# A change to a kernel

A Trainium2 kernel in raw Bass. Each change is traced through the code before it is run; then its result is given, and at the end why.

## The inputs

From the reference program:

~~~python
D_MODEL = 1024
BATCH = 1
SEQ = 512
DEPTH = 2
GRID_W = 64
CHUNK = 128
EPS = 1e-6
MIX_WIDTH = D_MODEL
RET_HEADS = 8
RET_DH = (MIX_WIDTH // 2) // RET_HEADS
RET_WIDTH = RET_HEADS * RET_DH
ROPE_BASE = 10000.0
NA_HEADS = 8
NA_DH = (MIX_WIDTH // 2) // NA_HEADS
NA_WIDTH = NA_HEADS * NA_DH
NA_WIN_R = 8
NA_WIN_C = 16
NA_QBLK = 16
AB_IN_DIM = 4 * RET_WIDTH + 3 * NA_WIDTH
SSD_INNER = 2 * D_MODEL
SSD_HEADDIM = 64
SSD_HEADS = SSD_INNER // SSD_HEADDIM
SSD_GROUPS = 4
SSD_HPG = SSD_HEADS // SSD_GROUPS
SSD_STATE = 128
SSD_CONV = 5
SSD_XBC = SSD_INNER + 2 * SSD_GROUPS * SSD_STATE
SSD_IN_DIM = SSD_INNER + SSD_XBC + 2 * SSD_HEADS
FFN_DIM = 2816
FFN_CONV = 3
N_EVEN = (DEPTH + 1) // 2
N_ODD = DEPTH // 2
CHUNK_2 = 64
N_MIXERS = 4
N_A = len(range(0, DEPTH, N_MIXERS))
N_B = len(range(1, DEPTH, N_MIXERS))
N_C = len(range(2, DEPTH, N_MIXERS))
N_D = len(range(3, DEPTH, N_MIXERS))
Q_BLOCK = 128
MLA_HEADS = 16
MLA_NOPE = 64
MLA_ROPE = 32
MLA_V = 64
def setup_inputs(seed=0):
    out = dict(first_inputs(seed))
    for name, value in second_inputs(seed + 1).items():
        if name != "x":
            out[name + "_2"] = value
    return out
def setup_inputs(seed=0):
    import zlib
    import numpy as np
    out = dict(_drawn_inputs(seed))
    spreads = {}
    factors = {'c_conv_b': 2.952,
     'norm_mix_2': 6.07,
     'norm_ffn_2': 3.682,
     'mla_q_norm_2': 8.0,
     'mla_kv_norm_2': 8.0,
     'mla_q_gain_2': 8.0,
     'mla_k_gain_2': 8.0,
     'mlstm_head_norm_2': 8.0}
    for name, (base, spread) in spreads.items():
        noise = np.random.default_rng([zlib.crc32(name.encode()), seed]).standard_normal(out[name].shape)
        drawn = base * np.exp(spread * noise) if base else spread * noise
        out[name] = __import__('jax').numpy.asarray(drawn.astype(out[name].dtype))
    for name, factor in factors.items():
        out[name] = (out[name] * factor).astype(out[name].dtype)
    return out
~~~

## The kernel

This version passes the check below. Parts that the changes do not touch are left out, as marked.

~~~python
import math
from contextlib import ExitStack
import numpy as np
import concourse.bass as bass
from concourse import mybir
F32 = mybir.dt.float32
F32R = mybir.dt.float32r
ALU = mybir.AluOpType
ACT = mybir.ActivationFunctionType
AX = mybir.AxisListType
P = 128
SEQ = 512
DM = 1024
KT = DM // P
NT = SEQ // P
EPS = 1e-6
HD = 64
BLOCK = 8 * P
RET_HEADS = 8
NA_HEADS = 8
GRID_W = 64
ROWS = SEQ // GRID_W
WIN_R, WIN_C, QBLK = 8, 16, 16
# ... lines 24 to 26 left out
MLA_HEADS, MLA_QK, MLA_NOPE, MLA_ROPE = 16, 96, 64, 32
# ... lines 28 to 37 left out
NEG = -1e30
# ... lines 39 to 42 left out
FIRST = {}
_at = 0
for _name, _n in STREAM:
    FIRST[_name] = _at
# ... lines 47 to 58 left out
TABLES = {"base": [("ident", P), ("ones", P)],
# ... lines 60 to 62 left out
TABLE_WORDS = {k: sum(n for _, n in v) for k, v in TABLES.items()}
RPB_READ = 48 * 15
# ... lines 65 to 97 left out
class At:
    def __init__(self, base, r=None, step=4):
        self.base, self.r, self.step = base, r, step
    def __add__(self, k):
        return At(self.base + k, self.r, self.step)
    def half(self):
        return At(self.base // 2, self.r, self.step // 2)
    def quarter(self):
        return At(self.base // 4, self.r, self.step // 4)
    def value(self, mult=1, plus=0):
        b = self.base * mult + plus
        return b if self.r is None else self.r * (self.step * mult) + b
def tiles(eng, lo, hi, group=4):
# ... lines 111 to 118 left out
def build(nc, A, stop=None):
    with ExitStack() as ctx:
        sems = {}
        def sem(name):
            if name not in sems:
                sems[name] = ctx.enter_context(nc.semaphore(name))
            return sems[name]
# ... lines 126 to 128 left out
        def place(name, n, dt=F32, at=None):
            if at is None:
                at = top[0]
                top[0] += (n + 7) // 8 * 8
            assert at + n <= words, (name, at, n, words)
            return nc.alloc_sbuf_tensor_at(name, [P, n], dt, offset=base_byte + 4 * at), at
        xT, _ = place("xT", KT * SEQ)
        wraw, w_at = place("wraw", 4 * BLOCK)
        wlo, _ = place("wlo", 4 * BLOCK, F32R, at=w_at)
        whi, _ = place("whi", 4 * BLOCK, F32R)
        hnhi, hn_at = place("hnhi", KT * SEQ, F32R)
        hnlo, _ = place("hnlo", KT * SEQ, F32R)
        ahi, a_at = place("ahi", 2 * SEQ, F32R)
        alo, _ = place("alo", 2 * SEQ, F32R)
        mT, m_at = place("mT", KT * SEQ)
        rstd, _ = place("rstd", SEQ)
        sq, sq_at = place("sq", 2 * SEQ)
        cols, _ = place("cols", NCOLS)
        base_t, _ = place("base_t", TABLE_WORDS["base"])
        stats, _ = place("stats", 32)
        arena_n = words - top[0]
        arena, arena_at = place("arena", arena_n)
        over_hn, _ = place("over_hn", 2 * KT * SEQ, at=hn_at)
        cq_parts, _ = place("cq_parts", 6 * SEQ, F32R, at=m_at)
        over_a, _ = place("over_a", 4 * SEQ, at=a_at)
        quarter_lo, _ = place("quarter_lo", 7 * QUARTER, F32R, at=arena_at + MLP_TILES * SEQ + 4 * 2 * QUARTER)
        odd_lo, _ = place("odd_lo", QUARTER, F32R, at=sq_at + QUARTER)
        tok_hi, _ = place("tok_hi", 4 * 2 * QUARTER, F32R, at=arena_at + MLP_TILES * SEQ)
        tok_lo, _ = place("tok_lo", 4 * 2 * QUARTER, F32R, at=m_at)
        ident, ones = base_t[:, 0:P], base_t[:, P:2 * P]
        bank = [ctx.enter_context(nc.psum_tensor(f"bank{i}", [P, SEQ], F32)) for i in range(8)]
        def tile(m, lo=0, hi=P):
            if isinstance(m, At):
                if m.r is None:
# ... lines 163 to 166 left out
        def col(name, i=0, lo=0, hi=P):
            if isinstance(i, At):
                if i.r is not None:
                    return cols[lo:hi, bass.ds(i.value(1, COL[name]), 1)]
                i = i.base
            return cols[lo:hi, COL[name] + i:COL[name] + i + 1]
        def xt(m):
            return xT[:, m * SEQ:(m + 1) * SEQ]
        def mt(m):
            return mT[:, m * SEQ:(m + 1) * SEQ]
# ... lines 177 to 194 left out
        def ordered(name):
            steps = [0]
            def step(eng, instruction):
                steps[0] += 1
                instruction.then_inc(sem(name), 1)
                eng.wait_ge(sem(name), steps[0])
            return step
        act_order, dve_order = ordered("act_order"), ordered("dve_order")
        def extra(b):
            return 5 * PAIRS * sum(b >= FIRST[f"mlp_down{f}"] for f in range(2))
# ... lines 205 to 214 left out
                sp.wait_ge(sem("w_used"), i.value(1, -3))
# ... lines 216 to 230 left out
                    sp.wait_ge(sem("w_used"), i.value(1, -3))
# ... lines 232 to 240 left out
                    sp.wait_ge(sem("w_used"), i.value(1, extra(rest) - 3))
# ... lines 242 to 278 left out
        def act_split(act, i):
            if i.base >= NBLOCKS:
                return
            slot = i.base % 4
            act.wait_ge(sem(f"w_loaded{slot}"), i.quarter().value(16, 16))
            act.activation(whi[:, slot * BLOCK:(slot + 1) * BLOCK], wraw[:, slot * BLOCK:(slot + 1) * BLOCK],
                           ACT.Copy).then_inc(sem("w_hi"), 1)
        def act_split_quarter(act, i, q):
            at = i % 4 * BLOCK + q * 2 * P
            act.wait_ge(sem(f"w_loaded{i % 4}"), i // 4 * 16 + 16)
            ins = act.activation(whi[:, at:at + 2 * P], wraw[:, at:at + 2 * P], ACT.Copy)
            if q == 3:
                ins.then_inc(sem("w_hi"), 1)
        def dve_split_quarter(dve, i, q):
            at = i % 4 * BLOCK + q * 2 * P
            dve.wait_ge(sem("w_hi"), i + 1)
            ins = dve.tensor_tensor(wlo[:, at:at + 2 * P], wraw[:, at:at + 2 * P], whi[:, at:at + 2 * P], ALU.subtract)
            if q == 3:
                ins.then_inc(sem("w_lo"), 1)
        def dve_split(dve, i):
            if i.base >= NBLOCKS:
                return
            slot = i.base % 4
            dve.wait_ge(sem("w_hi"), i.value(1, 1 + extra(i.base)))
            dve.tensor_tensor(low_home(i), wraw[:, slot * BLOCK:(slot + 1) * BLOCK],
                              whi[:, slot * BLOCK:(slot + 1) * BLOCK], ALU.subtract).then_inc(sem("w_lo"), 1)
        def dve_split_half(dve, i, part):
            at = i.base % 4 * BLOCK + part * (BLOCK // 2)
            dve.wait_ge(sem("w_hi"), i.base + 1)
            ins = dve.tensor_tensor(wlo[:, at:at + BLOCK // 2], wraw[:, at:at + BLOCK // 2], whi[:, at:at + BLOCK // 2],
                                    ALU.subtract)
            if part:
                ins.then_inc(sem("w_lo"), 1)
        def low_home(i):
# ... lines 313 to 316 left out
            at = i.base % 4 * BLOCK
            return wlo[:, at:at + BLOCK]
        def w_parts(i, c, n=P):
            at = (i.base % 4) * BLOCK + c
            return whi[:, at:at + n], low_home(i)[:, c:c + n]
        def three(pe, out, w, a, start, stop):
            (wh, wl), (ah, al) = w, a
            pe.matmul(out, wh, ah, start=start, stop=False)
            pe.matmul(out, wh, al, start=False, stop=False)
            return pe.matmul(out, wl, ah, start=False, stop=stop)
        def hn_parts(k):
            return hnhi[:, k * SEQ:(k + 1) * SEQ], hnlo[:, k * SEQ:(k + 1) * SEQ]
        def act_exp_ln(act):
            act.preload_act_table_set("natural_log_exp_and_others")
        UP_OF = ["ab_in", "up0", "c_in", "up1", "mla_d", "mlp_up0", "ml_in", "mlp_up1"]
# ... lines 332 to 337 stand in the diff
        X_PIECES = (0, 2, 4)
        def act_norm(act, n):
            g, g0 = NORM_G[n]
            for m in range(KT):
                if n == 0:
                    if m == 0:
                        act.wait_ge(sem("moved0"), 32)
# ... lines 345 to 362 stand in the diff
                    act_split(act, At(FIRST[UP_OF[n]] + 2))
        def act_square(act, m):
# ... lines 365 to 371 stand in the diff
            for m in range(lo, hi):
                dve.wait_ge(sem("norm_sq"), 8 * n + m + 1)
                ins = dve.tensor_tensor(mt(0), mt(0), mt(m), ALU.add)
                if m < KT - 1:
                    dve_order(dve, ins)
                else:
                    ins.then_inc(sem("norm_added"), 1)
        def pe_norm_sum(pe, n):
            if n == 0:
                pe.wait_ge(sem("base_loaded"), 32)
            pe.wait_ge(sem("norm_added"), n + 1)
            pe.matmul(bank[4][:, :], ones, mt(0), start=True, stop=True).then_inc(sem("norm_sum"), 1)
# ... lines 384 to 422 left out
        def dve_scaled(dve, name, m, norm, out, done, scale=None, view=None, hi=P):
            wait_up(dve, name, m)
            if m.base == 0:
                dve.wait_ge(sem("norm_rstd"), norm + 1)
            src, by = bank[m.base % 4][0:hi, :], rstd[0:hi, :]
            if view:
                src, by = src.rearrange(view, r=ROWS), by.rearrange(view, r=ROWS)
            if scale is None:
                dve.tensor_tensor(out, src, by, ALU.mult).then_inc(sem(done), 1)
            else:
                dve.scalar_tensor_tensor(out=out, in0=src, scalar=scale, in1=by, op0=ALU.mult, op1=ALU.mult)\
                    .then_inc(sem(done), 1)
# ... lines 435 to 441 stand in the diff
            for lo, hi, read, more in segments:
                if more == TOKENS:
                    pe_tokens(pe, name, lo, read)
                    continue
                for m in tiles(pe, max(lo, first), hi):
                    i = m + b0
                    pe.wait_ge(sem("w_lo"), i.value(1, 1 + extra(b0)))
                    if read:
# ... lines 450 to 456 stand in the diff
                        between(pe, m.base)
        def pe_up_first(pe, b0, norm, lags):
            def weights(b):
                pe.wait_ge(sem("w_lo"), b0 + b + 1 + extra(b0))
            for s in range(KT + max(lags[-1], 1)):
                for b, lag in enumerate(lags):
                    if lag:
                        continue
                    if s < KT:
# ... lines 466 to 472 stand in the diff
                for b, lag in enumerate(lags):
                    k = s - max(lag, 1)
# ... lines 475 to 492 stand in the diff
                b = FIRST[name] + lo + i
                pe.wait_ge(sem("w_lo"), b + 1 + extra(FIRST[name]))
                for t in range(NT):
# ... lines 496 to 503 left out
                mm.then_inc(sem("w_used"), 1)
# ... lines 505 to 520 left out
        def wait_up(eng, name, m):
            eng.wait_ge(sem("w_used"), m.value(1, FIRST[name] + 1 + extra(FIRST[name])))
        def act_high(act, name, k):
            src, ready, _ = MIXERS[name]
            ready(act, k)
            if k.base >= 2:
                act.wait_ge(sem("w_used"), k.value(1, FIRST[name] - 1 + extra(FIRST[name])))
            c = (k.base % 2) * SEQ
            act.activation(ahi[:, c:c + SEQ], src(k), ACT.Copy).then_inc(sem("a_hi"), 1)
        def dve_low_part(dve, name, k):
            dve.wait_ge(sem("a_hi"), k.value(1, A0[name] + 1))
            c = (k.base % 2) * SEQ
            dve.tensor_tensor(alo[:, c:c + SEQ], MIXERS[name][0](k), ahi[:, c:c + SEQ], ALU.subtract).then_inc(sem("a_lo"), 1)
        def split_at(name, K, k):
            return k.r is not None or {"c_out": 2, "ml_out": 1}.get(name, 0) <= k.base < K - 1
        def act_down(act, name, K, begun):
            b0 = FIRST[name]
# ... lines 538 to 543 left out
        def dve_down(dve, name, K, begun):
            b0 = FIRST[name]
            for lo, hi in ((0, 4), (4, K - 2), (K - 2, K)):
                for k in tiles(dve, lo, hi):
# ... lines 548 to 551 left out
                    if split_at(name, K, k):
                        dve_split(dve, k + (b0 + 2))
                    if name == "ml_out" and k.r is None and k.base in (1, 3):
                        dve_ml_gate(dve, 2 + k.base // 3)
        def pe_down(pe, name, K, d, free):
            b0 = FIRST[name]
            order = BANKS_FREED.get(name, (4, 5, 6, 7, 0, 1, 2, 3))
            def part(k, m):
# ... lines 560 to 566 stand in the diff
                    pe.wait_ge(sem("w_lo"), k.value(1, b0 + 1 + extra(b0)))
                    for m in order if lo == 0 else range(KT):
                        if lo == 0:
# ... lines 570 to 590 stand in the diff
                    pe_ssd_total(pe, 3)
                if name == "ml_out" and (k, lo) == (1, 0):
                    pe_ml_total(pe, 3)
                pe_row(pe, name, k, lo, hi)
        def pe_row(pe, name, k, lo, hi):
            if lo == 0:
                pe.wait_ge(sem("a_lo"), A0[name] + k + 1)
                pe.wait_ge(sem("w_lo"), FIRST[name] + k + 1 + extra(FIRST[name]))
            for m in BANKS_FREED[name][lo:hi]:
                if k == 0:
                    MIXERS[name][2](pe, m)
                mm = pe_product(pe, name, At(k), m)
            if hi == KT:
                mm.then_inc(sem("w_used"), 1)
        def pe_product(pe, name, k, m):
            c = (k.base % 2) * SEQ
            return three(pe, bank[m][:, :], w_parts(k + FIRST[name], m * P), (ahi[:, c:c + SEQ], alo[:, c:c + SEQ]),
# ... lines 608 to 685 stand in the diff
                    wait_down(dve, name, K, d, m)
                    dve.tensor_tensor(xt(m), xt(m), bank[m][:, :], ALU.add).then_inc(sem("x_ready"), 1)
                if m >= 1 and d < 7:
                    dve_low(dve, d + 1, m - 1)
                if m == 3:
                    dve_split(dve, At(FIRST[name] + K + 1))
        D_OF = {"ab_out": (0, 8), "down0": (1, 22), "c_out": (2, 16), "down1": (3, 22),
                "mla_o": (4, 8), "mlp_down0": (5, 32), "ml_out": (6, 8), "mlp_down1": (7, 32)}
        A0 = {}
        taken = 0
        for name_, (_, k_) in D_OF.items():
# ... lines 697 to 704 left out
        def act_ffn_up(act, f):
            b0 = FIRST[f"up{f}"]
            for lo, hi in ((0, 4), (4, 40), (40, 44)):
                for m in tiles(act, lo, hi):
# ... lines 709 to 714 left out
                    if m.base >= 4:
                        act.wait_ge(sem("ffn_hidden"), m.half().value(1, 22 * f - 1))
                    act.activation(cbuf(m), ubuf(m), ACT.Identity, bias=col("fb", m + 44 * f),
                                   scale=col("fw", m + (132 * f + 44))).then_inc(sem("ffn_center"), 1)
# ... lines 719 to 721 left out
        def dve_ffn_up(dve, f):
            b0 = FIRST[f"up{f}"]
            for lo, hi in ((0, 4), (4, 40), (40, 44)):
                for m in tiles(dve, lo, hi):
# ... lines 726 to 738 left out
                    dve.scalar_tensor_tensor(out=c[:, 1:SEQ], in0=u[:, 0:SEQ - 1], scalar=col("fw", m + 132 * f),
                                             in1=c[:, 1:SEQ], op0=ALU.mult, op1=ALU.add).then_inc(sem("ffn_left"), 1)
# ... lines 741 to 778 left out
        def summed(f, what, n=None):
# ... lines 780 to 787 left out
        HALF_N = SEQ // 2
# ... lines 789 to 818 left out
                sp.wait_ge(sem("w_lo"), i - 3 + extra(i))
# ... lines 820 to 822 left out
                sp.wait_ge(sem("w_lo"), max(split(f, q, n) for q in ("a11", "a12", "a22")))
# ... lines 824 to 831 left out
            pool.wait_ge(sem("w_used"), used(f, "a11", PAIRS - 1))
# ... lines 833 to 847 left out
            def high(q, n):
                if n == 0 or (q, n) == ("a22", 1):
                    act.wait_ge(sem("w_used"), plain_used(f, {"a11": 4, "s1": 4, "a12": 5, "s2": 5, "s3": 2, "s4": 2, "a22": 3}[q]))
                else:
                    act.wait_ge(sem("w_used"), used(f, q, n - 2 if q == "a22" else n - 1))
                if q in SUM_AT:
                    act.wait_ge(sem("sum_dve"), summed(f, q, n))
                    src = sum_raw(q)
                else:
                    wait_block(act, f, n, q == "a22")
                    src = block_raw(f, n, q)
                act.activation(quarter_hi(f, q, n), src, ACT.Copy).then_inc(sem("w_hi"), 1)
            def copy_z(n):
                act.wait_ge(sem("w_used"), used(f, "a11", n))
# ... lines 862 to 870 left out
                act.wait_ge(sem("w_used"), used(f, "s4", n))
                act.activation(pair_tile(n, 0, 1), pair_bank(n, "w"), ACT.Relu).then_inc(sem("mlp_relu"), 1)
            def relu_x(n):
                act.wait_ge(sem("w_used"), used(f, "a12", n))
                act.activation(pair_tile(n, 0, 0), pair_bank(n, "x"), ACT.Relu)
            def relu_z(n):
                act.wait_ge(sem("w_used"), used(f, "a22", n))
                act.activation(pair_tile(n, 1, 0), pair_bank(n, "z"), ACT.Relu).then_inc(sem("mlp_relu"), 1)
            def copy_w(n):
                act.wait_ge(sem("w_used"), used(f, "s1", n))
# ... lines 881 to 934 left out
            act.wait_ge(sem("w_lo"), split(f, "s4", PAIRS - 1))
            act_high(act, f"mlp_down{f}", At(0))
            act_high(act, f"mlp_down{f}", At(1))
            act.wait_ge(sem("w_used"), used(f, "s2", PAIRS - 1))
# ... lines 939 to 944 left out
            act.wait_ge(sem("w_used"), used(f, "a22", PAIRS - 1))
# ... lines 946 to 977 left out
                    dve.wait_ge(sem("w_lo"), split(f, q, n - 1))
# ... lines 979 to 983 left out
            def low(q, n):
                dve.wait_ge(sem("w_hi"), split(f, q, n))
                src = sum_raw(q) if q in SUM_AT else block_raw(f, n, q)
                dve.tensor_tensor(quarter_low(q, n), src, quarter_hi(f, q, n), ALU.subtract).then_inc(sem("w_lo"), 1)
            def sum_w(n):
                dve.wait_ge(sem("w_used"), used(f, "s2", n))
# ... lines 990 to 992 left out
                dve.wait_ge(sem("w_used"), used(f, "s3", n))
# ... lines 994 to 1054 left out
                pe.wait_ge(sem("w_lo"), split(f, q, n))
# ... lines 1056 to 1072 left out
                mm.then_inc(sem("w_used"), 1)
# ... lines 1074 to 1140 left out
        def pe_softmax(pe, n0, items, soft, turned, turn_banks, first, before, hook, begun, part=None, turn_ahead=False):
# ... lines 1142 to 1198 left out
                                       scale=items[n]["scale"][e], accum_out=stat(1, n, e)).then_inc(sem("item_exp"), 1)
                hook(act, n)
        def dve_softmax(dve, n0, items, soft, ready, hook, part=None):
# ... lines 1202 to 1342 left out
        def rows(h):
            return (h % 2) * HD, (h % 2) * HD + HD
# ... lines 1345 to 1385 left out
            dve.wait_ge(sem("base_loaded"), 32)
# ... lines 1387 to 1401 left out
                act.wait_ge(sem("w_used"), FIRST["ab_in"] + 28)
# ... lines 1403 to 1509 left out
            pool.wait_ge(sem("w_used"), FIRST["ab_in"] + 28)
# ... lines 1511 to 1528 left out
            def between(pe, m):
                if m == 4:
                    pe_columns(pe, 0, bank[5])
# ... lines 1532 to 1551 left out
            def ready(dve, n):
                dve.wait_ge(sem("na_table"), 6 * (n // 4) + 6)
                if n == 1:
                    dve.wait_ge(sem("ret_valued"), 15)
# ... lines 1556 to 1631 left out
            def between(pe, m):
                pe_dt(pe, {6: 0, 8: 1, 12: 2}.get(m))
                if m >= 21:
                    pe_turn(pe, 0, m - 21)
# ... lines 1636 to 1704 left out
            dve.wait_ge(sem("w_used"), Z0 + j + 1)
# ... lines 1706 to 1787 left out
            def added(j):
                pool.wait_ge(sem("group_sq"), j + 1)
                if j % 4 >= 2:
                    pool.wait_ge(sem("squares_added"), j // 4 * 3 + j % 4 - 1)
                if j % 4:
                    pool.tensor_tensor(ssd_squares(1), ssd_squares(1), ssd_squares(0), ALU.add).then_inc(sem("squares_added"), 1)
# ... lines 1794 to 1846 left out
                    pe.wait_ge(sem("w_lo"), Z0 + j + 1)
# ... lines 1848 to 1852 left out
                    mm.then_inc(sem("w_used"), 1)
# ... lines 1854 to 1880 left out
            def square(j):
                act.wait_ge(sem("ssd_gated"), j + 1)
                if j % 4 == 1:
                    act.wait_ge(sem("group_sum"), j // 4)
                elif j:
                    act.wait_ge(sem("squares_added"), j // 4 * 3 + max(j % 4 - 1, 0))
                act.activation(ssd_squares(j), tile(XC + j), ACT.Square).then_inc(sem("group_sq"), 1)
# ... lines 1888 to 2017 left out
        RMS = [(0, 3, "qn", Q_RANK), (3, 5, "kvn", KV_RANK)]
# ... lines 2019 to 2070 left out
                dve.wait_ge(sem("w_used"), FIRST["mla_d"] + 6)
# ... lines 2072 to 2096 left out
            def between(pe, m):
                if m == 3:
                    pe_latent_sums(pe, 0)
# ... lines 2100 to 2112 left out
                eng.wait_ge(sem("w_used"), PROJ[i][0] + 1)
# ... lines 2114 to 2128 left out
                pe.wait_ge(sem("w_lo"), b + 1)
# ... lines 2130 to 2142 left out
                mm.then_inc(sem("w_used" if LAST[i] else "proj_done"), 1)
# ... lines 2144 to 2280 left out
        MLA_ITEMS = [mla_item(n) for n in range(32)]
# ... lines 2282 to 2371 left out
                                   scale=MLA_ITEMS[m]["scale"][e], accum_out=mla_stat(1, m, e)).then_inc(sem("item_exp"), 1)
# ... lines 2373 to 2477 left out
            def between(pe, m):
                pe_ml_gates(pe, {5: 0, 6: 1, 8: 2}.get(m))
                if m == 4:
                    pe_columns(pe, 6, bank[7][:, 256:260])
# ... lines 2482 to 2610 left out
                    pe.wait_ge(sem("w_lo"), i + 1 + extra(i))
# ... lines 2612 to 2615 left out
                    mm.then_inc(sem("w_used"), 1)
# ... lines 2617 to 2657 left out
            def root(h):
                act.wait_ge(sem("group_sum"), h + 1 + 4)
                act_rsqrt(act, ml_bank(h, 2)[:, :], ml_r(h), 1.0 / 256, EPS, "group_rstd")
# ... lines 2661 to 2762 left out
        def ml_ready(eng, k):
            eng.wait_ge(sem("ml_out"), k.value(1, 1))
# ... lines 2765 to 2777 left out
        def hidden(kind, base):
            def ready(eng, k):
                eng.wait_ge(sem(kind), k.value(1, base + 1))
# ... lines 2781 to 2791 left out
        MIXERS = {"ab_out": (ab_src, ab_ready, ab_free), "c_out": (ssd_src, ssd_ready, ssd_free),
# ... lines 2793 to 2799 left out
        POST = {0: ("mix_post", 0), 1: ("ffn_post", 0), 2: ("mix_post", 8), 3: ("ffn_post", 8)}
# ... lines 2801 to 2805 left out
            return 2
        def act_out(act, name):
            d, K = D_OF[name]
# ... lines 2809 to 2821 stand in the diff
            d, K = D_OF[name]
            pe_down(pe, name, K, d, MIXERS[name][2])
        block = ctx.enter_context(nc.Block())
        @block.sync
        def _(sp):
# ... lines 2827 to 2834 left out
            load_x(2)
            sp.dma_start(base_t[:, :], A["t_base"]).then_inc(sem("base_loaded"), 16)
# ... lines 2837 to 2843 stand in the diff
        def _(pool):
            for v, c in CONSTS.items():
# ... lines 2846 to 2848 left out
            pool.dma_start(arena[:, AB_T["blk64"]:AB_T["blk64"] + TABLE_WORDS["ab"]], A["t_ab"])\
                .then_inc(sem("tables_loaded"), 16)
# ... lines 2851 to 2864 stand in the diff
            pool_pairs(pool, 0)
            pool.wait_ge(sem("w_used"), used(0, "a22", PAIRS - 1))
            pool.dma_start(arena[:, ML_T["stepF"]:ML_T["stepF"] + TABLE_WORDS["step"]], A["t_step"])\
# ... lines 2868 to 2871 left out
        def _(act):
            act.dma_start(cols[:, 0:KT], A["cols"][:, 0:KT]).then_inc(sem("moved0"), 16)
            act_exp_ln(act)
            act.wait_ge(sem("consts"), 3)
            act_split(act, At(0))
            act_norm(act, 0)
            act_ab_up(act)
            act_ab(act)
            act_out(act, "ab_out")
            act_ffn_up(act, 0)
            act_exp_ln(act)
            act_out(act, "down0")
# ... lines 2884 to 2900 left out
        def _(dve):
# ... lines 2902 to 3029 left out
    rows = [rpb.reshape(NA_HEADS, -1)[:, s:s + RPB_READ] for s in (15 * (15 - c) + 7 - r for c in range(QBLK) for r in range(ROWS))]
# ... lines 3031 to 3046 left out
~~~

## The check

Each version is built for the chip and then run in the instruction-level simulator with its race detector on. The run must end, and the outputs must be finite and agree with the reference within bounds. A version can fail by a data race, a semaphore race, a deadlock, NaN or inf, wrong values, a read of memory that it has not written, or a refusal by the build. The simulator fills memory that was never written with NaN and refuses most reads of bytes that still belong to an earlier tile.

## Change 1, to the kernel above

~~~diff
--- before.py
+++ after.py
@@ -332,6 +332,7 @@
         NORM_G = [("mix_pre", 0), ("ffn_pre", 0), ("mix_pre", 8), ("ffn_pre", 8),
                   ("mix2", 0), ("ffn2", 0), ("mix2", 8), ("ffn2", 8)]
         POSTED = (1, 2, 3, 4)
+        ROWS_BEFORE = (0, 8, 24, 40, 56, 72, 80, 88)
         def act_rsqrt(act, src, dst, scale, eps, done, lo=0, hi=P, power=-0.5):
             act_order(act, act.activation(dst, src, ACT.Ln, bias=const(eps, lo, hi), scale=scale))
             act.activation(dst, dst, ACT.Exp, scale=power).then_inc(sem(done), 1)
@@ -345,18 +346,8 @@
                     elif m in X_PIECES:
                         act.wait_ge(sem(f"moved{X_PIECES.index(m)}"), 16)
                 else:
-                    if n in POSTED and m == 0:
-                        act.wait_ge(sem("post_unit"), 10 * n - 8)
-                        act.activation(hn_parts(0)[0][:, 0:HALF], xt(0)[:, 0:HALF], ACT.Copy, scale=col(g, g0))
-                    act.wait_ge(sem("x_ready"), 8 * (n - 1) + m + 1)
-                if n in POSTED and m == 0:
-                    act.activation(hn_parts(0)[0][:, HALF:SEQ], xt(0)[:, HALF:SEQ], ACT.Copy, scale=col(g, g0))\
-                        .then_inc(sem("norm_hi"), 1)
-                    act_square(act, 0)
-                    continue
+                    act.wait_ge(sem("x_ready"), 8 * (n - 5) + m + 1)
                 act.activation(hn_parts(m)[0], xt(m), ACT.Copy, scale=col(g, g0 + m)).then_inc(sem("norm_hi"), 1)
-                if n in POSTED:
-                    act_square(act, m)
                 if n == 0 and m == 1 or n > 4 and m == 2:
                     act_split(act, At(FIRST[UP_OF[n]] + 1))
                 if m == 5 and n > 4:
@@ -365,7 +356,7 @@
             act.activation(mt(m), xt(m), ACT.Square).then_inc(sem("norm_sq"), 1)
         def dve_low(dve, n, m):
             g, g0 = NORM_G[n]
-            dve.wait_ge(sem("norm_hi"), 8 * n + m + 1)
+            dve.wait_ge(sem("norm_hi"), ROWS_BEFORE[n] + m + 1)
             dve.scalar_tensor_tensor(out=hn_parts(m)[1], in0=xt(m), scalar=col(g, g0 + m), in1=hn_parts(m)[0],
                                      op0=ALU.mult, op1=ALU.subtract).then_inc(sem("hn_ready"), 1)
         def dve_norm_sum(dve, n, lo, hi):
@@ -435,7 +426,10 @@
         def pe_up(pe, name, norm, segments, between=None):
             b0 = FIRST[name]
             first = 3 if norm in POSTED else 2
-            pe_up_first(pe, b0, norm, (0, 0, 1) if norm in POSTED else (0, 3) if norm else (0, 2))
+            if norm in POSTED:
+                pe_up_halves(pe, b0, norm)
+            else:
+                pe_up_first(pe, b0, norm, (0, 3) if norm else (0, 2))
             if between:
                 for m in range(first):
                     between(pe, m)
@@ -450,7 +444,7 @@
                         pe.wait_ge(sem(read), m.value(1, more))
                     for k in range(KT):
                         mm = three(pe, bank[m.base % 4][:, :], w_parts(i, k * P), hn_parts(k), k == 0, k == KT - 1)
-                        if m.r is None and m.base == first and k == (1 if norm in POSTED else 3):
+                        if m.r is None and m.base == first and k == (4 if norm in POSTED else 3):
                             pe_norm_sum(pe, norm)
                     mm.then_inc(sem("w_used"), 1)
                     if between and m.r is None:
@@ -466,7 +460,7 @@
                         if s == 0:
                             weights(b)
                         if b == 0:
-                            pe.wait_ge(sem("norm_hi"), 8 * norm + s + 1)
+                            pe.wait_ge(sem("norm_hi"), ROWS_BEFORE[norm] + s + 1)
                         (wh, wl), high = w_parts(At(b0 + b), s * P), hn_parts(s)[0]
                         pe.matmul(bank[b][:, :], wh, high, start=s == 0, stop=False)
                         pe.matmul(bank[b][:, :], wl, high, start=False, stop=False)
@@ -475,18 +469,55 @@
                     if not 0 <= k < KT:
                         continue
                     if b == 0:
-                        pe.wait_ge(sem("hn_ready"), 8 * norm + k + 1)
+                        pe.wait_ge(sem("hn_ready"), ROWS_BEFORE[norm] + k + 1)
                     if lag:
                         if k == 0:
                             weights(b)
-                            if norm in POSTED:
-                                pe.wait_ge(sem("post_unit"), 10 * norm - 7 + b)
                         mm = three(pe, bank[b][:, :], w_parts(At(b0 + b), k * P), hn_parts(k), k == 0, k == KT - 1)
                     else:
                         mm = pe.matmul(bank[b][:, :], w_parts(At(b0 + b), k * P)[0], hn_parts(k)[1], start=False,
                                        stop=k == KT - 1)
                     if k == KT - 1:
                         mm.then_inc(sem("w_used"), 1)
+        LAG = 4
+        def pe_up_halves(pe, b0, norm):
+            d = norm - 1
+            def term(b, k, c, w, a, stop=False):
+                return pe.matmul(bank[b][:, c:c + HALF], w_parts(At(b0 + b), k * P)[w], hn_parts(k)[a][:, c:c + HALF],
+                                 start=k == 0 and w == 0 and a == 0, stop=stop)
+            def begin(b, i):
+                if i == 0:
+                    pe.wait_ge(sem("w_lo"), b0 + b + 1 + extra(b0))
+                pe.wait_ge(sem("post_unit"), 16 * d + 8 * i + b + 1)
+                pe.wait_ge(sem("post_sq"), squared(d, "raw", b))
+            for i, c in enumerate(HALVES):
+                for s in range(KT + LAG):
+                    if s < KT:
+                        pe.wait_ge(sem("norm_hi"), ROWS_BEFORE[norm] + 8 * i + s + 1)
+                        for b in range(2):
+                            if s == 0:
+                                begin(b, i)
+                            term(b, s, c, 0, 0)
+                            term(b, s, c, 1, 0)
+                    k = s - 1
+                    if 0 <= k < KT:
+                        pe.wait_ge(sem("hn_ready"), ROWS_BEFORE[norm] + 8 * i + k + 1)
+                        for b in range(2):
+                            mm = term(b, k, c, 0, 1, k == KT - 1)
+                            if i and k == KT - 1:
+                                mm.then_inc(sem("w_used"), 1)
+                    k = s - LAG
+                    if k >= 0:
+                        if k == 0:
+                            begin(2, i)
+                        if i == 0 and k == SUM_AT_ROW:
+                            pe_post_sum(pe, d, 1)
+                        term(2, k, c, 0, 0)
+                        term(2, k, c, 0, 1)
+                        mm = term(2, k, c, 1, 0, k == KT - 1)
+                if i:
+                    mm.then_inc(sem("w_used"), 1)
+        SUM_AT_ROW = 5
         TOKENS = "tokens"
         def pe_tokens(pe, name, lo, read):
             for i in range(4):
@@ -560,7 +591,7 @@
                 return pe_product(pe, name, k, m)
             if name in FIRST_ROWS:
                 pe_down_first(pe, name)
-            last = K - 1 if d < 4 else K - 2
+            last = K - 2
             for lo, hi in ((2, last),) if name in FIRST_ROWS else ((0, 1), (1, last)):
                 for k in tiles(pe, lo, hi):
                     pe.wait_ge(sem("a_lo"), k.value(1, A0[name] + 1))
@@ -570,21 +601,51 @@
                             free(pe, m)
                         mm = part(k, m)
                     mm.then_inc(sem("w_used"), 1)
-            skew = K - 1 - last
-            for s in range(KT + 2 * skew):
-                if s in (0, 2 * skew):
+            if d < 4:
+                pe_down_halves(pe, name, K, d)
+                return
+            for s in range(KT + 2):
+                if s in (0, 2):
                     k = last + (s > 0)
                     pe.wait_ge(sem("a_lo"), A0[name] + k + 1)
                     pe.wait_ge(sem("w_lo"), b0 + k + 1 + extra(b0))
-                if skew and s < KT:
+                if s < KT:
                     mm = part(At(K - 2), s)
                     if s == KT - 1:
                         mm.then_inc(sem("w_used"), 1)
-                if s >= 2 * skew:
-                    m = s - 2 * skew
+                if s >= 2:
+                    m = s - 2
                     part(At(K - 1), m).then_inc(sem("down_done" if m < KT - 1 else "w_used"), 1)
-            if d < 4:
-                pe_post(pe, d)
+        def pe_down_halves(pe, name, K, d):
+            b0 = FIRST[name]
+            def ready(k):
+                pe.wait_ge(sem("a_lo"), A0[name] + k + 1)
+                pe.wait_ge(sem("w_lo"), b0 + k + 1 + extra(b0))
+            def half(k, m, c, stop=False):
+                a = k % 2 * SEQ + c
+                out, (wh, wl) = bank[m][:, c:c + HALF], w_parts(At(b0 + k), m * P)
+                pe.matmul(out, wh, ahi[:, a:a + HALF], start=False, stop=False, skip_group_check=bool(c))
+                pe.matmul(out, wh, alo[:, a:a + HALF], start=False, stop=False, skip_group_check=bool(c))
+                return pe.matmul(out, wl, ahi[:, a:a + HALF], start=False, stop=stop, skip_group_check=bool(c))
+            ready(K - 2)
+            for m in range(KT):
+                if m < 4:
+                    pe_product(pe, name, At(K - 2), m)
+                else:
+                    half(K - 2, m, 0)
+            ready(K - 1)
+            for m in range(KT):
+                half(K - 1, m, 0, True).then_inc(sem("down_done"), 1)
+            for m in range(4, KT):
+                pe.wait_ge(sem("post_sq"), squared(d, 0, m))
+                mm = half(K - 2, m, HALF)
+            mm.then_inc(sem("w_used"), 1)
+            for m in range(KT):
+                if m == 0:
+                    pe.wait_ge(sem("post_added"), added(d, "scaled"))
+                if m == 3:
+                    pe_post_sum(pe, d, 0)
+                half(K - 1, m, HALF, True).then_inc(sem("down_done" if m < KT - 1 else "w_used"), 1)
         def pe_down_first(pe, name):
             for k, lo, hi in FIRST_ROWS[name]:
                 if name == "c_out" and (k, lo) == (1, 2):
@@ -608,78 +669,170 @@
                          k.r is None and k.base == 0, k.r is None and k.base == D_OF[name][1] - 1)
         def wait_down(eng, name, K, d, m):
             if m < KT - 1:
-                eng.wait_ge(sem("down_done"), 7 * d + m + 1)
+                eng.wait_ge(sem("down_done"), 60 + 7 * (d - 4) + m + 1)
             else:
                 eng.wait_ge(sem("w_used"), FIRST[name] + K + extra(FIRST[name]))
         HALF = SEQ // 2
         HALVES = (0, HALF)
-        def post_squares(c):
-            return bank[c // HALF][:, c:c + HALF]
-        def post_sq(m):
-            return over_hn[:, m * SEQ:(m + 1) * SEQ]
+        SUM_BANKS = (0, 3)
+        def post_sum(i):
+            return bank[SUM_BANKS[i]][:, 0:HALF]
+        def post_sq(m, c):
+            return over_hn[:, m * SEQ + c:m * SEQ + c + HALF]
+        def post_parts(c):
+            return hn_parts(7)[1][:, c:c + HALF], hn_parts(6)[1][:, c:c + HALF]
+        def round_ones():
+            return hn_parts(5)[1][:, HALF:HALF + P]
+        X_BY_DVE = (0, 1, 4)
+        def x_added(d, i, m):
+            if m in X_BY_DVE:
+                return sem("x_dve"), len(X_BY_DVE) * (2 * d + i) + X_BY_DVE.index(m) + 1
+            return sem("x_pool"), (KT - len(X_BY_DVE)) * (2 * d + i) + m - sum(j < m for j in X_BY_DVE) + 1
+        def wait_half(eng, name, K, d, i, m):
+            if i and m == KT - 1:
+                eng.wait_ge(sem("w_used"), FIRST[name] + K + extra(FIRST[name]))
+            else:
+                eng.wait_ge(sem("down_done"), 15 * d + 8 * i + m + 1)
+        SQUARES = ([(0, m) for m in range(KT)] + [(1, 0), ("raw", 0), (0, "sum"), (1, 1), ("raw", 1), (1, 2), ("raw", 2)]
+                   + [(1, m) for m in range(3, KT)] + [(1, "sum")])
+        def squared(d, i, m):
+            return len(SQUARES) * d + SQUARES.index((i, m)) + 1
+        ADDED = {"scaled": 1, ("sum", 0): 2, ("low", 0): 3, ("sum", 1): 4, ("low", 1): 5}
+        def added(d, what):
+            return len(ADDED) * d + ADDED[what]
+        def post_gain(d, m):
+            return POST[d][0], POST[d][1] + m
         def act_post(act, name, K, d):
-            act_split(act, At(FIRST[name] + K + 1))
+            g, g0 = NORM_G[d + 1]
+            nxt = FIRST[name] + K
+            def square(i, m):
+                c = HALVES[i]
+                wait_half(act, name, K, d, i, m)
+                act.activation(post_sq(m, c), bank[m][:, c:c + HALF], ACT.Square).then_inc(sem("post_sq"), 1)
+            def raw(m):
+                act.activation(mt(m)[:, HALF:SEQ], bank[m][:, HALF:SEQ], ACT.Copy, scale=col(*post_gain(d, m)))\
+                    .then_inc(sem("post_sq"), 1)
+            def sum_high(i):
+                act.wait_ge(sem("post_added"), added(d, ("sum", i)))
+                act.activation(post_parts(HALVES[i])[0], post_sq(0, HALVES[i]), ACT.Copy).then_inc(sem("post_sq"), 1)
+            def root(i):
+                act.wait_ge(sem("post_sum"), 2 * d + i + 1)
+                act_rsqrt(act, post_sum(i), rstd[:, HALVES[i]:HALVES[i] + HALF], 1.0 / DM, EPS, "post_rstd")
+            def high(i, m):
+                c = HALVES[i]
+                act.wait_ge(*x_added(d, i, m))
+                act.activation(hn_parts(m)[0][:, c:c + HALF], xt(m)[:, c:c + HALF], ACT.Copy, scale=col(g, g0 + m))\
+                    .then_inc(sem("norm_hi"), 1)
+            act_split(act, At(nxt + 1))
+            act.activation(round_ones(), ones, ACT.Copy)
             for m in range(KT):
-                wait_down(act, name, K, d, m)
-                act.activation(post_sq(m), bank[m][:, :], ACT.Square).then_inc(sem("post_sq"), 1)
-            act_split(act, At(FIRST[name] + K + 2))
-            for c in HALVES:
-                act.wait_ge(sem("post_sum"), 2 * d + (1 if c == 0 else 2))
-                act_rsqrt(act, post_squares(c), rstd[:, c:c + HALF], 1.0 / DM, EPS, "post_rstd")
-        def pe_post(pe, d):
-            for c in HALVES:
-                pe.wait_ge(sem("post_scaled"), 2 * d + (2 if c else 1))
-                for m in (KT - 2, 0, KT - 1):
-                    if m == 0:
-                        pe.wait_ge(sem("post_added"), d + 1)
-                    else:
-                        pe.wait_ge(sem("post_sq"), 8 * d + m + 1)
-                    mm = pe.matmul(post_squares(c), ones, post_sq(m)[:, c:c + HALF], start=m == KT - 2, stop=m == KT - 1)
-                mm.then_inc(sem("post_sum"), 1)
-            pe.wait_ge(sem("post_rstd"), 2 * d + 1)
-            pe_busy(pe, bank[0], 5)
-        def pe_busy(pe, out, n):
-            for _ in range(n):
-                pe.matmul(out[:, 0:2 * P], ones, base_t[:, 0:2 * P], start=True, stop=True)
-        def dve_post(dve, name, K, d, g, g0):
-            dve_split(dve, At(FIRST[name] + K + 1))
-            dve.wait_ge(sem("post_sq"), 8 * d + 1)
-            dve.tensor_scalar(mt(0), bank[0][:, :], col(g, g0), None, ALU.mult).then_inc(sem("post_scaled"), 1)
-            dve.wait_ge(sem("post_scaled"), 2 * d + 1)
-            for m in range(1, KT - 2):
-                dve.wait_ge(sem("post_sq"), 8 * d + m + 1)
-                ins = dve.tensor_tensor(post_sq(0), post_sq(0), post_sq(m), ALU.add)
-                if m < KT - 3:
+                square(0, m)
+            square(1, 0)
+            raw(0)
+            sum_high(0)
+            square(1, 1)
+            raw(1)
+            square(1, 2)
+            raw(2)
+            root(0)
+            for m in range(3, KT):
+                square(1, m)
+                if m == 5:
+                    high(0, 0)
+                if m == 6:
+                    high(0, 1)
+            act_split(act, At(nxt + 2))
+            for m in range(2, KT):
+                high(0, m)
+            sum_high(1)
+            root(1)
+            for m in range(KT):
+                high(1, m)
+                act_square(act, m)
+        def pe_post_sum(pe, d, i):
+            pe.wait_ge(sem("post_added"), added(d, ("low", i)))
+            if i:
+                pe.wait_ge(sem("post_unit"), 16 * d + SUM_BANKS[1] + 1)
+            else:
+                pe.wait_ge(sem("post_sq"), squared(d, "raw", 0))
+            high, low = post_parts(HALVES[i])
+            pe.matmul(post_sum(i), round_ones(), high, start=True, stop=False)
+            pe.matmul(post_sum(i), round_ones(), low, start=False, stop=True).then_inc(sem("post_sum"), 1)
+        def dve_post(dve, name, K, d):
+            n = d + 1
+            g, g0 = POST[d]
+            ng, ng0 = NORM_G[n]
+            def add(i, m):
+                c = HALVES[i]
+                dve.wait_ge(sem("post_sq"), squared(d, i, m))
+                ins = dve.tensor_tensor(post_sq(0, c), post_sq(0, c), post_sq(m, c), ALU.add)
+                if m < KT - 1:
                     dve_order(dve, ins)
                 else:
                     ins.then_inc(sem("post_added"), 1)
-            dve.tensor_scalar(mt(1), bank[1][:, :], col(g, g0 + 1), None, ALU.mult).then_inc(sem("post_scaled"), 1)
-            dve_split_half(dve, At(FIRST[name] + K + 2), 0)
+            def sum_low(i):
+                high, low = post_parts(HALVES[i])
+                dve.wait_ge(sem("post_sq"), squared(d, i, "sum"))
+                dve.tensor_tensor(low, post_sq(0, HALVES[i]), high, ALU.subtract).then_inc(sem("post_added"), 1)
+            def unit(i, m):
+                c = HALVES[i]
+                y, by = mt(m)[:, c:c + HALF], rstd[:, c:c + HALF]
+                if m == 0:
+                    dve.wait_ge(sem("post_rstd"), 2 * d + i + 1)
+                if i == 0:
+                    dve.wait_ge(sem("post_sq"), squared(d, "raw" if m < 3 else 1, m))
+                if m == 0 and i == 0:
+                    dve.wait_ge(sem("post_added"), added(d, "scaled"))
+                if m == 0 or i and m < 3:
+                    dve.tensor_tensor(y, y, by, ALU.mult).then_inc(sem("post_unit"), 1)
+                else:
+                    dve.scalar_tensor_tensor(out=y, in0=bank[m][:, c:c + HALF], scalar=col(g, g0 + m), in1=by,
+                                             op0=ALU.mult, op1=ALU.mult).then_inc(sem("post_unit"), 1)
+            def x_add(i, m):
+                c = HALVES[i]
+                dve.wait_ge(sem("post_unit"), 16 * d + 8 * i + m + 1)
+                dve.tensor_tensor(xt(m)[:, c:c + HALF], xt(m)[:, c:c + HALF], mt(m)[:, c:c + HALF], ALU.add)\
+                    .then_inc(x_added(d, i, m)[0], 1)
+            def low(i, m):
+                c = HALVES[i]
+                dve.wait_ge(sem("norm_hi"), ROWS_BEFORE[n] + 8 * i + m + 1)
+                dve.scalar_tensor_tensor(out=hn_parts(m)[1][:, c:c + HALF], in0=xt(m)[:, c:c + HALF], scalar=col(ng, ng0 + m),
+                                         in1=hn_parts(m)[0][:, c:c + HALF], op0=ALU.mult, op1=ALU.subtract)\
+                    .then_inc(sem("hn_ready"), 1)
+            def rows(i, lag, after):
+                for m in range(KT + lag):
+                    if m < KT:
+                        unit(i, m)
+                        if m in X_BY_DVE:
+                            x_add(i, m)
+                    if m >= lag:
+                        low(i, m - lag)
+                    after(m)
+            def between(m):
+                if m == 3:
+                    dve_split(dve, At(FIRST[name] + K + 2))
+                if m >= 7:
+                    add(1, m - 4)
+            dve_split(dve, At(FIRST[name] + K + 1))
+            dve.wait_ge(sem("post_sq"), squared(d, 0, 0))
+            dve.tensor_scalar(mt(0)[:, 0:HALF], bank[0][:, 0:HALF], col(g, g0), None, ALU.mult).then_inc(sem("post_added"), 1)
+            for m in range(1, KT):
+                add(0, m)
+            sum_low(0)
+            add(1, 1)
+            add(1, 2)
+            rows(0, 2, between)
+            add(1, 6)
+            add(1, 7)
+            sum_low(1)
+            rows(1, 2, lambda m: None)
+        def pool_post(pool, d):
             for i, c in enumerate(HALVES):
-                dve.wait_ge(sem("post_rstd"), 2 * d + i + 1)
-                y, x = mt(0)[:, c:c + HALF], xt(0)[:, c:c + HALF]
-                dve.tensor_tensor(y, y, rstd[:, c:c + HALF], ALU.mult).then_inc(sem("post_unit"), 1)
-                dve.wait_ge(sem("post_unit"), 10 * d + 2 * i + 1)
-                dve.tensor_tensor(x, x, y, ALU.add).then_inc(sem("x_ready" if i else "post_unit"), 1)
-                if i == 0:
-                    dve_split_half(dve, At(FIRST[name] + K + 2), 1)
-            dve.wait_ge(sem("post_scaled"), 2 * d + 2)
-            dve.tensor_tensor(mt(1), mt(1), rstd[:, :], ALU.mult).then_inc(sem("post_unit"), 1)
-            dve.wait_ge(sem("post_unit"), 10 * d + 4)
-            dve.tensor_tensor(xt(1), xt(1), mt(1), ALU.add).then_inc(sem("x_ready"), 1)
-            for m in range(2, KT + 2):
-                if m == 3:
-                    dve.wait_ge(sem("post_unit"), 10 * d + 5)
-                    dve.tensor_tensor(xt(2), xt(2), mt(2), ALU.add).then_inc(sem("x_ready"), 1)
-                if m < KT:
-                    dve.scalar_tensor_tensor(out=mt(m), in0=bank[m][:, :], scalar=col(g, g0 + m), in1=rstd[:, :],
-                                             op0=ALU.mult, op1=ALU.mult).then_inc(sem("post_unit"), 1)
-                dve_low(dve, d + 1, m - 2)
-        def pool_post(pool, d):
-            pool.wait_ge(sem("x_ready"), 8 * d + 3)
-            for m in range(3, KT):
-                pool.wait_ge(sem("post_unit"), 10 * d + m + 3)
-                pool.tensor_tensor(xt(m), xt(m), mt(m), ALU.add).then_inc(sem("x_ready"), 1)
+                for m in range(KT):
+                    if m not in X_BY_DVE:
+                        pool.wait_ge(sem("post_unit"), 16 * d + 8 * i + m + 1)
+                        pool.tensor_tensor(xt(m)[:, c:c + HALF], xt(m)[:, c:c + HALF], mt(m)[:, c:c + HALF], ALU.add)\
+                            .then_inc(x_added(d, i, m)[0], 1)
         def dve_add(dve, name, K, d):
             for m in range(KT + 1):
                 if m < KT:
@@ -2809,13 +2962,13 @@
             act_down(act, name, K, begun(name))
             if d < 4:
                 act_post(act, name, K, d)
-            if d < 7:
+            elif d < 7:
                 act_norm(act, d + 1)
         def dve_out(dve, name):
             d, K = D_OF[name]
             dve_down(dve, name, K, begun(name))
             if d < 4:
-                dve_post(dve, name, K, d, *POST[d])
+                dve_post(dve, name, K, d)
             else:
                 dve_add(dve, name, K, d)
         def pe_out(pe, name):
@@ -2837,7 +2990,7 @@
             sp.dma_start(cols[:, KT:NCOLS], A["cols"][:, KT:NCOLS]).then_inc(sem("base_loaded"), 16)
             sp_stream(sp)
             for m in range(KT):
-                sp.wait_ge(sem("x_ready"), 56 + m + 1)
+                sp.wait_ge(sem("x_ready"), 24 + m + 1)
                 sp.dma_start(A["out"][m * P:(m + 1) * P, :], xt(m)).then_inc(sem("out_stored"), 16)
             sp.wait_ge(sem("out_stored"), 16 * KT)
         @block.gpsimd
@@ -2851,14 +3004,12 @@
             pool.dma_start(arena[:, NA_BIAS:NA_BIAS + NA_HEADS * RPB_READ], A["rpb"]).then_inc(sem("side_loaded"), 16)
             pool_na_tables(pool)
             pool_post(pool, 0)
-            pool.wait_ge(sem("x_ready"), 8)
             pool.dma_start(arena[:, SSD_T["stepF"]:SSD_T["stepF"] + TABLE_WORDS["step"]], A["t_step"])\
                 .then_inc(sem("tables_loaded"), 16)
             pool_post(pool, 1)
             pool_decays(pool)
             pool_post(pool, 2)
             pool_post(pool, 3)
-            pool.wait_ge(sem("x_ready"), 24)
             pool.dma_start(arena[:, MLA_T["mmask"]:MLA_T["mmask"] + TABLE_WORDS["mla"]], A["t_mla"])\
                 .then_inc(sem("tables_loaded"), 16)
             pool_mla(pool)
~~~

### Trace

1. Hunks in order.
- `ROWS_BEFORE`: new bases for `norm_hi` and `hn_ready`.
- `act_norm`: posted branch removed; `x_ready` base `8 * (n - 5)`.
- `dve_low`, `pe_up_first`: use `ROWS_BEFORE`; `post_unit` wait removed.
- `pe_up`: calls `pe_up_halves`; `pe_norm_sum` at k == 4.
- `pe_up_halves`: banks 0 to 2 by halves; `post_unit`, `post_sq`, `w_used`.
- `pe_down`, `pe_down_halves`: last two rows by halves; `down_done`, `skip_group_check`; `pe_busy` removed.
- `wait_down`: base 60.
- `post_sum` in banks 0 and 3; `post_parts`, `round_ones` in `hnlo`; `x_dve`, `x_pool`.
- `act_post`, `pe_post_sum`, `dve_post`, `pool_post` rewritten.
- `act_out` uses `elif`; store waits `24 + m + 1`; two Pool `x_ready` waits removed.

2. Counts. `norm_hi`: 8 for norm 0, 16 each for norms 1 to 4, giving 8, 24, 40, 56, 72, then 80, 88: matches. `down_done`: 8 + 7 = 15 per d, 60 after d = 3. `x_ready` now comes from `dve_add` only: n = 5 waits 1 to 8, d = 7 gives 25 to 32. `post_unit` is 16 per d. ScalarE's `post_sq` order is (0,0..7), (1,0), raw0, sum0, (1,1), raw1, (1,2), raw2, (1,3..7), sum1: 21 entries, as in `SQUARES`. `post_added` order scaled, sum0, low0, sum1, low1 matches `ADDED`. `between` at m = 7, 8, 9 adds rows 3, 4, 5, so all of rows 1 to 7 are summed. `x_added` for m = 2, 3, 5, 6, 7 gives 1 to 5. `w_used` gets two increments for two rows and three for three blocks.

3. Is there a cycle? PE at second-half m == 3 needs low0, which needs ScalarE `sum_high(0)`, which follows `square(1, 0)` (`down_done` 9, given at m == 0) and VectorE sum0. All are earlier. `root(0)` follows squares (1,1), (1,2), given at m = 1, 2. VectorE `unit(0, m)` needs square (1,m); ScalarE `high(0, 0)` after square (1,5) needs only `unit(0, 0)`, and `high(0, 1)` follows (1,6). VectorE order is unit 0, 1, 2, low 0, unit 3, low 1, unit 4; `low(0, 1)` needs (1,6), which depends on PE alone. `pe_post_sum(d, 1)` at s = 9 needs low1, after `rows(0)`, `add(1, 7)` and `sum_high(1)`; none needs later PE work. `dve_split(K + 2)` at m == 3 needs ScalarE's split after square (1,7), not behind `high(0, 2)`. The graph is acyclic.

4. PSUM engine pairs in the down phase. For banks 4 to 7, `half(K - 2, m, HALF)` waits `squared(d, 0, m)`. For banks 0 to 3, `half(K - 1, m, HALF)` follows the wait for `squared(d, 0, 7)`, and ScalarE's count covers squares 0 to 3. VectorE's read of bank 0 follows `squared(d, 0, 0)`, and PE waits "scaled" before writing bank 0; `square(1, 0)` follows that write. `unit(0, m)` reads bank m after raw or square (1,m), ScalarE's last read there. `post_sum(0)` waits raw0; `root(0)` reads bank 0 while `unit(0, 0)` uses SBUF only. These pairs are ordered.

5. PSUM in the up phase. `begin(0, 0)` waits `post_unit` 1, which follows `post_rstd`, so `root(0)` is done with bank 0. Banks 1, 2: `post_unit` 2, 3 plus raw. In half 1, `unit(1, m<3)` reads SBUF. `post_sum(1)` in bank 3 overwrites columns 0:256 after `post_unit` 4; `unit(1, 3)` reads columns 256:512 after `post_rstd`, so after both the matmul and `root(1)`. Tile m = 3 then writes bank 3 after PE's wait on `hn_ready` for half 1 row 7, emitted after `unit(1, 7)`. `pe_norm_sum` on bank 4 is covered likewise. No collision arises.

6. Written-bits. The Trainium skill, "PSUM — Partial Sum Buffer", states that a first matmul clears the bits of the whole bank, data kept. In `term`, start is set at k = 0 of each half; the half-0 group of each bank stops (s = 8 for banks 0, 1; s = 11 for bank 2) before half 1 starts, so finished data survive. `post_sum(0)` starts in bank 0 after its last write at m == 0; `post_sum(1)` starts in bank 3 after all of its down writes. Down halves never start. Half 0 stops and half 1 continues with `skip_group_check`; the same page says the last flag changes nothing. Sums are intact.

7. SBUF aliases. `over_hn` words 0 to 4095 are `hnhi`, so `post_sq(m, c)` shares bytes with `hn_parts(m)[0]`. `high(0, m)` overwrites `post_sq(m, 0)`: read by `add(0, m)` and `sum_low(0)`, both before `unit(0, m)` through `post_sum` and `post_rstd`. Half 1 is the same through `root(1)`. `post_parts(0)` is `hnlo` rows 7, 6, columns 0:256; `low(0, 7)` and `low(0, 6)` overwrite them after `post_rstd`, hence after PE's read. `round_ones` is `hnlo` row 5, columns 256:384; `low(1, 5)` follows `root(1)`, after the second sum. `round_ones` has no increment of its own; `square(0, 0)` follows it on ScalarE, and PE reaches it through low0, which rests on later `post_sq` counts. The skill's PSUM page calls the ScalarE queue strict FIFO; the write and PE's read are on different engines with a semaphore chain from a later ScalarE instruction. All these operands are F32R SBUF, written under the name read.

8. `mT`. `raw(m)` writes columns 256:512 of rows 0 to 2 after `wait_half(1, m)`, a `down_done` past `a_lo` for the last row, so mixer reads of `mT` are over. `unit(1, m<3)` reads them after `post_rstd`, later on ScalarE than raw. `unit(0, 0)` waits "scaled". `act_square(m)` overwrites the full `mt(m)`: `high(1, m)` waited for the half-1 add, and `high(0, m)` earlier for the half-0 add. It reads full `xt(m)` under the same waits. `low(i, m)` reads Pool's `xt` through `norm_hi`. `post_sq(0, c)` chain: `dve_order` on each add but the last, which `sum_high` waits for; `sum_low` waits on the "sum" entry. Ordered throughout.

9. `rstd`. `root(i)` writes halves; the later norm write follows `norm_sum`, after `norm_sq`, after `high(1, m)`, after `unit(1, m)`. The previous readers in `dve_scaled` precede the down phase.

10. Removed Pool waits. Previously `x_ready` 8 was Pool's own increment. Now the table DMA into `arena` follows `pool_post`, whose waits on `post_unit` up to 16 imply that `ab_out` finished on PE and that VectorE's mixer reads are done. The DMA does not touch `xt` or `mt`, and Pool's adds do not touch `arena`. The wait at 24 was already passed. The table positions are left out.

11. Semaphore increments. `post_sq` comes from ScalarE only, `post_added` and `post_unit` from VectorE, `down_done` from PE; `x_dve` and `x_pool` are split by engine. `w_used`: PE only, with matmuls completing in order per the Trainium skill, "TensorE: Matmul & The Clock Gate". The callers of `dve_norm_sum` are left out. Extra bank use in `between` hooks (bank 5, `pe_dt`) runs after `pe_up_halves`, so after all `unit` reads.

12. Weighing. Counts agree, no cycle appears, and each bank and alias hand-over has a chain. The riskiest new access is `post_sum(1)` starting in bank 3 while its second half is still unread by VectorE; it is closed by `pe.wait_ge(sem("post_unit"), 16 * d + SUM_BANKS[1] + 1)` and by `post_rstd` before `unit(1, 3)`. Residual risk lies in `round_ones` ordering and the group check. The version is expected to pass.

Verdict before the run: it passes the check (chance of passing: 66 in 100).

### Result

The version passed the check. It also gave the right result on a Trainium2 chip.

## Why change 1 passed

A near version read memory that it had not written, or went out of bounds:

~~~text
RuntimeError: Attempt to read data for sbuf tensor base_t_61 (id: 18) accessed memory that's potentially conflicting with
  - round_ones_68 (line 134, 
~~~

From that version to this one:

~~~diff
--- before.py
+++ after.py
@@ -145,5 +145,5 @@
         sq, sq_at = place("sq", 2 * SEQ)
         cols, _ = place("cols", NCOLS)
-        base_t, base_at = place("base_t", TABLE_WORDS["base"])
+        base_t, _ = place("base_t", TABLE_WORDS["base"])
         stats, _ = place("stats", 32)
         arena_n = words - top[0]
@@ -153,5 +153,4 @@
         over_a, _ = place("over_a", 4 * SEQ, at=a_at)
         quarter_lo, _ = place("quarter_lo", 7 * QUARTER, F32R, at=arena_at + MLP_TILES * SEQ + 4 * 2 * QUARTER)
-        round_ones, _ = place("round_ones", P, F32R, at=base_at + P)
         odd_lo, _ = place("odd_lo", QUARTER, F32R, at=sq_at + QUARTER)
         tok_hi, _ = place("tok_hi", 4 * 2 * QUARTER, F32R, at=arena_at + MLP_TILES * SEQ)
@@ -683,4 +682,6 @@
         def post_parts(c):
             return hn_parts(7)[1][:, c:c + HALF], hn_parts(6)[1][:, c:c + HALF]
+        def round_ones():
+            return hn_parts(5)[1][:, HALF:HALF + P]
         X_BY_DVE = (0, 1, 4)
         def x_added(d, i, m):
@@ -724,4 +725,5 @@
                     .then_inc(sem("norm_hi"), 1)
             act_split(act, At(nxt + 1))
+            act.activation(round_ones(), ones, ACT.Copy)
             for m in range(KT):
                 square(0, m)
@@ -755,6 +757,6 @@
                 pe.wait_ge(sem("post_sq"), squared(d, "raw", 0))
             high, low = post_parts(HALVES[i])
-            pe.matmul(post_sum(i), round_ones[:, :], high, start=True, stop=False)
-            pe.matmul(post_sum(i), round_ones[:, :], low, start=False, stop=True).then_inc(sem("post_sum"), 1)
+            pe.matmul(post_sum(i), round_ones(), high, start=True, stop=False)
+            pe.matmul(post_sum(i), round_ones(), low, start=False, stop=True).then_inc(sem("post_sum"), 1)
         def dve_post(dve, name, K, d):
             n = d + 1
@@ -3026,6 +3028,4 @@
             act_norm(act, 0)
             act_ab_up(act)
-            act.wait_ge(sem("base_loaded"), 32)
-            act.activation(round_ones[:, :], ones, ACT.Copy)
             act_ab(act)
             act_out(act, "ab_out")
~~~

The most fragile new operand is the F32R ones matrix for `pe_post_sum`. Here `round_ones()` returns `hn_parts(5)[1][:, HALF:HALF + P]`, a slice of `hnlo`, written and read under that one name. `act.activation(round_ones(), ones, ACT.Copy)` refills it in every `act_post`, since `low(1, 5)` later overwrites those columns. PE reads it after `added(d, ("low", i))`, and `low(1, 5)` comes after `post_rstd` for half 1, hence after both sums.

The near version placed `round_ones` at `base_at + P`, exactly over `ones = base_t[:, P:2 * P]`, and copied into it once. Those bytes then belonged to `round_ones`, while other lines still read them as `base_t`; the message names `base_t_61` against `round_ones_68`. The refused read is likely a later read of `ones`, such as the matmul in `pe_norm_sum`; the message does not name the instruction.

The rule comes from the message: the simulator refuses most reads under one tensor of bytes last written under another. Overlays such as `over_hn` survive because each name writes before it reads. Here `ones` is only read. On a chip the in-place copy would likely leave 1.0 unchanged (not run).

The trace in hindsight. Step 7 decided it: `round_ones` lies in `hnlo` row 5, is written under the name read, and is overwritten only after the second sum. One slip there: "All these operands are F32R SBUF" is false for `post_sq`, whose tensor `over_hn` is placed with the default F32. Step 7's ordering of the `round_ones` write rested on queue order plus a later instruction's increment; the race detector accepted it. The simulator accepted `skip_group_check`, and the chip result was right. Step 3 overstated twice: `high(0, 0)` waits on `x_dve` from `x_add(0, 0)`, not on `unit(0, 0)` alone, and square (1,6) stands behind `high(0, 0)` on ScalarE, so it depends on VectorE as well as PE; `x_add(0, 0)` precedes `low(0, 1)`, so no cycle follows. Step 4's "ScalarE's last read there" is false for bank 3, which `root(1)` reads later; that read follows `unit(0, 3)` through `post_unit` and `post_sum`. The bank 5 and `pe_dt` remarks in step 11, step 9's earlier `rstd` readers and step 10's table positions rested on left-out lines.

To carry over. When a change needs a constant under another dtype, check whether the new tensor overlays bytes that other lines still read under the old name. A copy into scratch bytes must be written under the name read, and refilled after each reuse of that scratch.
